# A change to a kernel

A Trainium2 kernel in Tile. Each change is traced through the code before it is run; then its result is given, and at the end why.

## The inputs

From the reference program:

~~~python
D_MODEL = 2048
BATCH = 1
SEQ = 256
DEPTH = 1
HEAD_DIM = 128
N_HEADS_TOTAL = D_MODEL // HEAD_DIM
N_DIFF_HEADS = N_HEADS_TOTAL // 2
N_MOBA_HEADS = N_HEADS_TOTAL - N_DIFF_HEADS
DIFF_SUB = HEAD_DIM // 2
DIFF_W = N_DIFF_HEADS * HEAD_DIM
MOBA_W = N_MOBA_HEADS * HEAD_DIM
MIX_W = DIFF_W + MOBA_W
IN_COLS = 3 * DIFF_W + 3 * MOBA_W
ROPE_THETA = 500000.0
ROT_FRACTION = 4
MOBA_BLOCK = 256
MOBA_TOPK = 3
MOBA_Q_CHUNK = 32
DIFF_Q_CHUNK = 128
FFN_DIM = 5632
CONV_W = 3
LN_EPS = 1e-5
RMS_EPS = 1e-5
DEEPNORM_ALPHA = (2.0 * DEPTH) ** 0.25
DEEPNORM_BETA = (8.0 * DEPTH) ** -0.25
DIFF_SCALE = DIFF_SUB ** -0.5
MOBA_SCALE = HEAD_DIM ** -0.5
kernel_name = "hymba_diffattn_moba_convffn_deepnorm"
_drawn_inputs = setup_inputs
def setup_inputs(seed: int = 0) -> dict:
    key = jax.random.key(seed)
    ks = jax.random.split(key, 16)
    f32 = jnp.float32
    x = jax.random.normal(ks[0], (BATCH, SEQ, D_MODEL), f32)
    w_in = jax.random.normal(ks[1], (DEPTH, D_MODEL, IN_COLS), f32) * D_MODEL ** -0.5
    col_scale = np.ones((IN_COLS,), np.float32)
    col_scale[2 * DIFF_W:3 * DIFF_W] = DEEPNORM_BETA
    col_scale[3 * DIFF_W + 2 * MOBA_W:] = DEEPNORM_BETA
    w_in = w_in * jnp.asarray(col_scale)
    lambda_q1 = jax.random.normal(ks[2], (DEPTH, DIFF_SUB), f32) * 0.1
    lambda_k1 = jax.random.normal(ks[3], (DEPTH, DIFF_SUB), f32) * 0.1
    lambda_q2 = jax.random.normal(ks[4], (DEPTH, DIFF_SUB), f32) * 0.1
    lambda_k2 = jax.random.normal(ks[5], (DEPTH, DIFF_SUB), f32) * 0.1
    subln_g = 1.0 + 0.02 * jax.random.normal(ks[6], (DEPTH, HEAD_DIM), f32)
    w_out = jax.random.normal(ks[7], (DEPTH, MIX_W, D_MODEL), f32) * (MIX_W ** -0.5 * DEEPNORM_BETA)
    ln1_g = 1.0 + 0.02 * jax.random.normal(ks[8], (DEPTH, D_MODEL), f32)
    ln1_b = 0.02 * jax.random.normal(ks[9], (DEPTH, D_MODEL), f32)
    w_up = jax.random.normal(ks[10], (DEPTH, D_MODEL, 2 * FFN_DIM), f32) * (D_MODEL ** -0.5 * DEEPNORM_BETA)
    conv_w = jax.random.normal(ks[11], (DEPTH, CONV_W, FFN_DIM), f32) * CONV_W ** -0.5
    conv_b = 0.02 * jax.random.normal(ks[12], (DEPTH, FFN_DIM), f32)
    w_down = jax.random.normal(ks[13], (DEPTH, FFN_DIM, D_MODEL), f32) * (FFN_DIM ** -0.5 * DEEPNORM_BETA)
    ln2_g = 1.0 + 0.02 * jax.random.normal(ks[14], (DEPTH, D_MODEL), f32)
    ln2_b = 0.02 * jax.random.normal(ks[15], (DEPTH, D_MODEL), f32)
    return {"x": x, "w_in": w_in, "lambda_q1": lambda_q1, "lambda_k1": lambda_k1,
            "lambda_q2": lambda_q2, "lambda_k2": lambda_k2, "subln_g": subln_g,
            "w_out": w_out, "ln1_g": ln1_g, "ln1_b": ln1_b, "w_up": w_up,
            "conv_w": conv_w, "conv_b": conv_b, "w_down": w_down,
            "ln2_g": ln2_g, "ln2_b": ln2_b}
def setup_inputs(seed=0):
    import zlib
    import numpy as np
    out = dict(_drawn_inputs(seed))
    spreads = {}
    factors = {'lambda_k2': 6.342,
     'subln_g': 22.26,
     'ln1_g': 7.716,
     'ln1_b': 7.487,
     'conv_b': 8.0,
     'ln2_g': 7.737,
     'ln2_b': 7.666}
    for name, (base, spread) in spreads.items():
        noise = np.random.default_rng([zlib.crc32(name.encode()), seed]).standard_normal(out[name].shape)
        drawn = base * np.exp(spread * noise) if base else spread * noise
        out[name] = __import__('jax').numpy.asarray(drawn.astype(out[name].dtype))
    for name, factor in factors.items():
        out[name] = (out[name] * factor).astype(out[name].dtype)
    return out
~~~

## The kernel

This version passes the check below. Parts that the changes do not touch are left out, as marked.

~~~python
import math
from contextlib import ExitStack
import numpy as np
import concourse.bass as bass
import concourse.tile as tile
from concourse import mybir
from concourse.masks import make_identity
from concourse._compat import with_exitstack
F32 = mybir.dt.float32
F32R = mybir.dt.float32r
AF = mybir.ActivationFunctionType
ALU = mybir.AluOpType
P = 128
D = 2048
S = 256
HD = 128
NH = 16
NDIFF = 8
# ... lines 19 to 21 left out
FT = FFN // P
# ... lines 23 to 25 left out
ALPHA = 2.0 ** 0.25
DIFF_SCALE = SUB ** -0.5
MOBA_SCALE = HD ** -0.5
LAM_INIT = 0.8 - 0.6 * math.exp(0.0)
MASKED = -3.0e38
C_G1, C_B1, C_W, C_CB, C_SG = 0, KT, 2 * KT, 2 * KT + 3 * FT, 2 * KT + 4 * FT
N_COLS = C_SG + 1
PAIRED = 2
WARM = 10
PAIRED_END = 4
PT = FT // 2
# ... lines 37 to 44 stand in the diff
    nc = tc.nc
    PE, DVE, ACT, POOL, SP = nc.tensor, nc.vector, nc.scalar, nc.gpsimd, nc.sync
    def pool(name, bufs=1, space=None):
        kw = {} if space is None else {"space": space}
        return ctx.enter_context(tc.tile_pool(name=name, bufs=bufs, **kw))
    keep = pool("keep")
    splits = pool("splits", 6)
    work = pool("work", 2)
    psum = pool("psum", 1, bass.MemoryType.PSUM)
    dram = pool("dram", 1, bass.MemoryType.DRAM)
    ctx.enter_context(tc.manual_schedule())
    bank = [psum.tile([P, 512], F32, name=f"bank{i}") for i in range(8)]
    loaded, parts, waiting = {}, {}, {}
    stream = []
    for n in range(2):
        for p in range(VP):
            stream.append(("v", p, n, None))
    for h in range(NH):
        stream.append(("q", h, 0, a["w_qk"][h, 0]))
        stream.append(("k", h, 0, a["w_qk"][h, 1]))
    for half in range(2):
        for j in range(8):
            stream.append(("o", half, j, a["w_o"][half, j]))
    for f in range(FT):
        stream.append(("g", f, 0, a["w_u"][f, 0]))
        stream.append(("u", f, 0, a["w_u"][f, 1]))
    for p in range(PT - 2, PT):
        stream.append(("d", p, 0, p))
    for j, p in enumerate((*range(PT - LATE, PT), PT - LATE - 1, *range(EARLY, PT - LATE - 1))):
        stream.append(("d", p, 1, j))
    NS = len(stream)
    first_q = 2 * VP
    first_o = next(i for i, s in enumerate(stream) if s[0] == "o")
    first_u = next(i for i, s in enumerate(stream) if s[0] == "g")
    first_d = next(i for i, s in enumerate(stream) if s[0] == "d")
    def pieces(i, half=None):
        cuts = [0, 2048] if half is None and stream[i][0] != "v" else [0, 1024, 2048]
        both = [(x, y) for x, y in zip(cuts, cuts[1:])]
        return [p for p in both if half is None or p[0] // 1024 == half]
# ... lines 84 to 86 left out
    def raw_tile(last=False):
        n = turn.pop(0)
        if not last:
            turn.append(n)
        return keep.tile([P, 2048], F32, name="raw", tag=f"raw{n}"), n
    def load_down(t, p, n):
        b = t.rearrange("p (b c) -> p b c", c=512)
        src = [a["w_d"][2 * p + k][:, n * 1024:(n + 1) * 1024].rearrange("p (b c) -> p b c", c=512) for k in range(2)]
        SP.dma_start(b[:, 0:4:3], src[0])
        SP.dma_start(b[:, 1:3], src[1])
    def load(i):
# ... lines 98 to 110 left out
        for x, y in pieces(i):
            if stream[i][0] == "v":
                _, p, n, _ = stream[i]
# ... lines 114 to 119 left out
    def by_dma(i, half):
        kind, h, _, _ = stream[i]
        return kind == "k" and h < NDIFF and half == 1
    def split(i, half, both=None):
# ... lines 124 to 126 left out
        if both is None:
            o = MOVE_AT if stream[i][0] in "vod" or i - first_u in (0, 1) else 0
            hi, lo = (splits.tile([P, 1088], F32R, name=n)[:, o:o + 1024] for n in ("hi", "lo"))
        else:
            hi, lo = both[:, half], both[:, 2 + half]
        for x, y in pieces(i, half):
# ... lines 133 to 135 left out
            if by_dma(i, half):
                ACT.activation(lo[:, s], t[:, x:y], AF.Copy, scale=-1.0)
                POOL.dma_start(lo[:, s], t[:, x:y], accum_op=ALU.add)
            ACT.activation(hi[:, s], t[:, x:y], AF.Copy)
            if not by_dma(i, half):
                DVE.tensor_tensor(lo[:, s], t[:, x:y], hi[:, s].bitcast(F32), ALU.subtract)
        parts[i, half] = (hi, lo)
    def split_hi(i, half):
# ... lines 144 to 146 left out
        hi, lo = (splits.tile([P, 1088], F32R, name=n)[:, o:o + 1024] for n in ("hi", "lo"))
        t = loaded[i] if half == 0 else loaded.pop(i)
        ACT.activation(hi, t[:, half * 1024:half * 1024 + 1024], AF.Copy)
        parts[i, half] = (hi, lo)
        waiting[i, half] = t
    def split_lo(i, half):
        if (i, half) in waiting:
            hi, lo = parts[i, half]
            t = waiting.pop((i, half))
            DVE.tensor_tensor(lo, t[:, half * 1024:half * 1024 + 1024], hi.bitcast(F32), ALU.subtract)
    def split_first(i):
        t = loaded.pop(i)
        for c in range(2):
            parts[i, c] = tuple(splits.tile([P, 1088], F32R, name=n)[:, MOVE_AT:MOVE_AT + 1024] for n in ("hi", "lo"))
        for k in range(2):
            split_x(2 * i + k, 2 * i + k + 1)
            for c in range(2):
                hi, lo = (x[:, k * 512:k * 512 + 512] for x in parts[i, c])
                src = t[:, c * 1024 + k * 512:c * 1024 + k * 512 + 512]
                ACT.activation(hi, src, AF.Copy)
                DVE.tensor_tensor(lo, src, hi.bitcast(F32), ALU.subtract)
    def weights(i, x, w):
        hi, lo = parts[i, x // 1024]
        return hi[:, x % 1024:x % 1024 + w], lo[:, x % 1024:x % 1024 + w]
    x2 = keep.tile([P, KT, 2, S], F32R, name="x2", tag="t2")
    xh, xl = x2[:, :, 0], x2[:, :, 1]
    z = keep.tile([P, 2, D], F32, name="z")
    xraw = z.rearrange("p t d -> p (t d)")
    def load_x(k0, k1):
        SP.dma_start(xraw[:, k0 * S:k1 * S], a["xT"][:, k0:k1].rearrange("p k t -> p (k t)"))
    def split_x(k0, k1):
        t = xraw[:, k0 * S:k1 * S].rearrange("p (k t) -> p k t", t=S)
        ACT.activation(xh[:, k0:k1], t, AF.Copy)
        DVE.tensor_tensor(xl[:, k0:k1], t, xh[:, k0:k1].bitcast(F32), ALU.subtract)
    cst = {}
    FOUR = {"cos_d": 0, "sin_d": 1, "mask": 2}
    def load_table(n):
        t = cst["four"][:, FOUR[n]] if n in FOUR else keep.tile([P, S], F32, name=n)
        SP.dma_start(t, a[n])
        cst[n] = t
    def load_consts():
        cst["four"] = keep.tile([P, 4, S], F32, name="four")
        for n in ("cos_d", "sin_d", "mask"):
            load_table(n)
        lam4 = cst["four"][:, 3].rearrange("p (a b) -> p a b", b=SUB)
        vec = keep.tile([P, N_COLS], F32, name="vec")
        SP.dma_start(vec, a["vecs"])
        cst["vec"] = vec
        src = a["lams"]
        SP.dma_start(lam4, bass.AP(tensor=src.tensor, offset=src.offset, ap=[[0, P], [SUB, 4], [1, SUB]]))
        ident = keep.tile([P, P], F32, name="ident")
        make_identity(nc, ident)
        cst["ident"] = ident
        half = keep.tile([P, 2], F32, name="half")
        POOL.memset(half, -0.5)
        cst["half"] = half
        cst["lam4"] = lam4
    def lambdas():
        vec, lam4 = cst["vec"], cst["lam4"]
        pr = keep.tile([P, 2, SUB], F32, name="pr", tag="sin_m")
        DVE.tensor_tensor(pr[:, 0], lam4[:, 0], lam4[:, 1], ALU.mult)
        DVE.tensor_tensor(pr[:, 1], lam4[:, 2], lam4[:, 3], ALU.mult)
        ls = keep.tile([P, 4], F32, name="ls")
        DVE.reduce_sum(ls[:, 0:2], pr, axis=mybir.AxisListType.X)
        ACT.activation(ls[:, 2:4], ls[:, 0:2], AF.Exp)
        nlam = keep.tile([P, 2], F32, name="nlam")
        DVE.tensor_tensor(nlam[:, 0:1], ls[:, 3:4], ls[:, 2:3], ALU.subtract)
        DVE.tensor_scalar(nlam[:, 1:2], nlam[:, 0:1], -LAM_INIT, None, op0=ALU.add)
        cst["nlam"] = nlam[:, 1:2]
        sg = keep.tile([P, 1], F32, name="sg")
        DVE.tensor_scalar(sg, vec[:, C_SG:C_SG + 1], 1.0 - LAM_INIT, None, op0=ALU.mult)
        cst["sg"] = sg
    def mm(out, lhsT, rhs, start, stop):
        PE.matmul(out, lhsT, rhs, start=start, stop=stop)
    def mm_feature(dst, i, t2):
        for k in range(KT):
            if k == KT // 2:
                middle(i)
            wh, wl = weights(i, k * P, P)
            mm(dst, wh, t2[:, k].rearrange("p j t -> p (j t)"), k == 0, False)
            mm(dst[:, 0:S], wl, t2[:, k, 0], False, k == KT - 1)
    def added(dst, src):
        ACT.activation(dst, src[:, S:2 * S], AF.Copy)
        DVE.tensor_tensor(dst, src[:, 0:S], dst, ALU.add)
    def mm_token(dst, i, x, ah, al, first, last):
        w = [weights(i, x + c * 512, 512) for c in range(len(dst))]
        for c, d in enumerate(dst):
            mm(d, ah, w[c][0], first, False)
        for c, d in enumerate(dst):
            mm(d, ah, w[c][1], False, False)
        for c, d in enumerate(dst):
            mm(d, al, w[c][0], False, last)
    heads = {}
    def head(j, h):
        if j not in heads:
            heads[j] = keep.tile([P, NH, S], F32R, name=("mh", "ml")[j], tag=("ma", "mb")[j])
        return heads[j][:, h]
    vals = keep.tile([P, 4, 2, 512], F32, name="val", tag="big")
    att = {}
    after = {}
    LATER = 9
    def at(step, fn, *args, rank=LATER):
        after.setdefault(step, []).append((rank, len(after.get(step, ())), fn, args))
# ... lines 250 to 262 stand in the diff
        if j == 0:
            att[h] = work.tile([P, 2, S], F32, name="m1")
        added(att[h][:, j], qk_bank(h, j))
    def rope(h):
        qk = att[h]
        if h < NDIFF:
            c, s = cst["cos_d"], cst["sin_d"]
            mask = [(j + 8) % 16 if j < 16 else j for j in range(32)]
        else:
            c, s = cst["cos_m"], cst["sin_m"]
            mask = [(j + 16) % 32 for j in range(32)]
        c, s = (t.unsqueeze(1).broadcast_to([P, 2, S]) for t in (c, s))
        sh = work.tile([P, 2, S], F32, name="sh", bufs=1)
        DVE.stream_shuffle(sh.rearrange("p j t -> p (j t)"), qk.rearrange("p j t -> p (j t)"), mask)
        DVE.tensor_tensor(qk, qk, c, ALU.mult)
        DVE.tensor_tensor(sh, sh, s, ALU.mult)
        DVE.tensor_tensor(qk, qk, sh, ALU.add)
    def products(h):
        qk = att.pop(h)
        n = 2 if h < NDIFF else 1
# ... lines 283 to 290 left out
    def scores(h):
        n = 2 if h < NDIFF else 1
        scale = DIFF_SCALE if h < NDIFF else MOBA_SCALE
        mx = work.tile([P, 4], F32, name="mx")
        nm = work.tile([P, 4], F32, name="nm")
        es = []
        for j in range(n):
            e = e_place(j)
            sb = score_banks(h)[j]
            for t, (o, w) in enumerate(((0, P), (P, 2 * P))):
                DVE.tensor_tensor_reduce(
                    e[:, o:o + w], sb[:, o:o + w], cst["mask"][:, 2 * P - w:], scale=1.0, scalar=MASKED,
                    op0=ALU.add, op1=ALU.max, accum_out=mx[:, 2 * j + t:2 * j + t + 1])
            es.append(e)
        DVE.tensor_scalar(nm[:, :2 * n], mx[:, :2 * n], -scale, None, op0=ALU.mult)
        att[h] = es, nm, scale
    def exps(h):
        es, nm, scale = att[h]
        n = len(es)
        sm = work.tile([P, 4], F32, name="sm")
# ... lines 311 to 316 left out
    def probs(h):
        es, sm = att[h]
        n = len(es)
        rs = work.tile([P, 4], F32, name="rs")
        DVE.reciprocal(rs[:, :2 * n], sm[:, :2 * n])
        if n == 2:
            DVE.tensor_scalar(rs[:, 2:4], rs[:, 2:4], cst["nlam"], None, op0=ALU.mult)
        p = es[0]
        for t, (o, w) in enumerate(((0, P), (P, 2 * P))):
            if n == 2:
                DVE.tensor_scalar(es[1][:, o:o + w], es[1][:, o:o + w], rs[:, 2 + t:3 + t], None, op0=ALU.mult)
                DVE.scalar_tensor_tensor(p[:, o:o + w], p[:, o:o + w], rs[:, t:t + 1], es[1][:, o:o + w],
                                         op0=ALU.mult, op1=ALU.add)
            else:
                DVE.tensor_scalar(p[:, o:o + w], p[:, o:o + w], rs[:, t:t + 1], None, op0=ALU.mult)
        att[h] = p
# ... lines 333 to 342 stand in the diff
        src = OB[:, S:2 * S]
        hi, lo = head(0, h), head(1, h)
        if scale is None:
            ACT.activation(hi, src, AF.Copy)
            DVE.tensor_tensor(lo, src, hi.bitcast(F32), ALU.subtract)
        else:
            ACT.activation(hi, src, AF.Copy, scale=scale)
            DVE.scalar_tensor_tensor(lo, src, scale, hi.bitcast(F32), op0=ALU.mult, op1=ALU.subtract)
    def out_diff(h):
        pt, v = att[h], vals[:, h // 4]
        c = slice((h % 4) * HD, (h % 4 + 1) * HD)
        mm(OB[:, 0:P], pt[:, 0:P], v[:, 0, c], True, True)
        mm(OB[:, P:2 * P], pt[:, P:2 * P], v[:, 0, c], True, False)
        mm(OB[:, P:2 * P], pt[:, 2 * P:3 * P], v[:, 1, c], False, True)
    def out_norm(h):
        on = work.tile([P, S], F32, name="on")
        ss = work.tile([P, 2], F32, name="ss")
        rr = work.tile([P, 2], F32, name="rr")
        for t in range(2):
            o = slice(t * P, (t + 1) * P)
            ACT.activation(on[:, o], OB[:, o], AF.Square, accum_out=ss[:, t:t + 1])
        DVE.tensor_scalar(ss, ss, 1.0 / HD, RMS_EPS, op0=ALU.mult, op1=ALU.add)
        POOL.tensor_tensor(rr, ss, cst["half"], ALU.pow)
        att[h] = on, rr
    def out_scaled(h):
        on, rr = att[h]
        for t in range(2):
            o = slice(t * P, (t + 1) * P)
            ACT.activation(on[:, o], OB[:, o], AF.Copy, scale=rr[:, t:t + 1])
        att[h] = on
    def out_diff_t(h):
        on = att.pop(h)
        for t in range(2):
            PE.transpose(OB[:, S + t * P:S + (t + 1) * P], on[:, t * P:(t + 1) * P], cst["ident"])
    def out_moba(h):
        pt, v = att.pop(h), vals[:, h // 4]
        c = slice((h % 4) * HD, (h % 4 + 1) * HD)
        mm(OB[:, S:2 * S], v[:, 0, c], pt[:, 0:S], True, False)
        mm(OB[:, S + P:2 * S], v[:, 1, c], pt[:, S:S + P], False, True)
    gb = {}
    stats = {}
    def load_gb(which, both):
        for j, n in enumerate(("g", "b")):
            t = both[:, j]
            src = a[f"ln{which}_{n}"]
            SP.dma_start(t, bass.AP(tensor=src.tensor, offset=src.offset, ap=[[0, P], [1, D]]))
            gb[n] = t
    def z_piece(t, c, src, ln, w=512, alpha=ALPHA):
        s = slice(c * w, (c + 1) * w)
        DVE.scalar_tensor_tensor(z[:, t, s], z[:, t, s], alpha, src, op0=ALU.mult, op1=ALU.add)
        if (ln, t) not in stats:
            stats[ln, t] = work.tile([P, D // w, 6], F32, name=f"st{w}")
        DVE.bn_stats(stats[ln, t][:, c], z[:, t, s])
    def ln_stats(t, ln):
        mv = work.tile([P, 2], F32, name="mv")
        ve = work.tile([P, 1], F32, name="ve")
        rstd = work.tile([P, 1], F32, name="rstd")
        DVE.bn_aggr(mv, stats[ln, t].rearrange("p c s -> p (c s)"))
        DVE.tensor_scalar(ve, mv[:, 1:2], LN_EPS, None, op0=ALU.add)
        POOL.tensor_tensor(rstd, ve, cst["half"][:, 0:1], ALU.pow)
        return mv, rstd
    kept = {}
    def act_ring():
        if "ring" not in kept:
            t = kept["ring"] = keep.tile([P, 4096], F32, name="ring", tag="mb")
            kept["raw"], kept["gb"] = t[:, 1536:3584], t[:, 3584:]
            kept["parts"], kept["sums"] = (dram.tile([PT - LATE, P, 4, S], F32R, name=n) for n in ("dparts", "dsums"))
        return kept["ring"][:, 0:1536].rearrange("p (n k t) -> p n k t", k=2, t=S)
    def act_pair(p):
        return act_ring()[:, p % 3]
    def act_spill(p):
        SP.dma_start(kept["parts"][p].bitcast(F32), side["x"].bitcast(F32))
        if p < EARLY or p in sevens:
            SP.dma_start(kept["sums"][p].bitcast(F32), side["sp"].bitcast(F32))
    def act_back(i):
        if i >= NS or stream[i][2] == 0 or stream[i][1] >= PT - LATE:
            return
        _, p, _, j = stream[i]
        if "back" not in kept:
            kept["back"] = keep.tile([P, 4, 4, S], F32R, name="back", tag="big")
        t = down_slot()[:, 14:].rearrange("p a (b t) -> p (a b) t", t=S) if i == NS - 1 else kept["back"][:, j % 4]
        POOL.dma_start(t, kept["parts"][p])
        for h in range(2):
            aparts[i, h] = t[:, 2 * h], t[:, 2 * h + 1]
        if seven(i):
            if "sback" not in kept:
                kept["sback"] = keep.tile([P, 2, 4, S], F32R, name="sback", tag="mb")
            t = kept["sback"][:, j % 2]
            POOL.dma_start(t, kept["sums"][p])
            sums[i] = [(t[:, 2 * h, k * P:(k + 1) * P], t[:, 2 * h + 1, k * P:(k + 1) * P]) for h in range(2)
                       for k in range(2)]
    def down_slot():
        if "slot" not in kept:
            kept["slot"] = keep.tile([P, 16, 512], F32R, name="slot", tag="t2")
        return kept["slot"]
    gates = {}
    def gate_in(f, g):
        vec = cst["vec"]
        gates[f] = work.tile([P, S], F32, name="gc", tag="on")
        ACT.activation(gates[f], g, AF.Identity, bias=vec[:, C_CB + f:C_CB + f + 1],
                       scale=vec[:, C_W + 2 * FT + f:C_W + 2 * FT + f + 1])
    def gate_taps(f, g):
        gc = gates[f]
        w = [cst["vec"][:, C_W + j * FT + f:C_W + j * FT + f + 1] for j in range(2)]
        DVE.scalar_tensor_tensor(gc[:, 1:], g[:, 0:S - 1], w[1], gc[:, 1:], op0=ALU.mult, op1=ALU.add)
        DVE.scalar_tensor_tensor(gc[:, 2:], g[:, 0:S - 2], w[0], gc[:, 2:], op0=ALU.mult, op1=ALU.add)
    def gate_out(f):
        ACT.activation(gates[f], gates[f], AF.Silu)
    def act_out(f, u):
        DVE.tensor_tensor(act_pair(f // 2)[:, f % 2], u, gates.pop(f), ALU.mult)
    aparts, sums = {}, {}
# ... lines 454 to 459 stand in the diff
        if "ends" not in kept:
            kept["ends"] = keep.tile([P, 6, 3 * P], F32R, name="ends", tag="e")
        n = 2 * (p - PT + LATE) + k
        hi, lo = (work.tile([P, S], F32R, name=g, tag="pt") if (p, k) == (PT - 1, 1) else
                  kept["ends"][:, 3 * j + n, 0:S] for j, g in enumerate(("ah", "al")))
        src = act_pair(p)[:, k]
        ACT.activation(hi, src, AF.Copy)
        DVE.tensor_tensor(lo, src, hi.bitcast(F32), ALU.subtract)
        for j, (kind, q, _, _) in enumerate(stream):
            if kind == "d" and q == p:
                aparts[j, k] = (hi, lo)
    gap = []
    def act_sums(i):
# ... lines 473 to 479 stand in the diff
        DVE.tensor_tensor(f[0][:, 0], a21, a11, ALU.subtract)
        DVE.tensor_tensor(f[0][:, 1], a22, a21, ALU.subtract)
        DVE.tensor_tensor(f[1][:, 0], f[0][:, 1], a11, ALU.add)
        DVE.tensor_tensor(f[1][:, 1], a12, f[1][:, 0], ALU.subtract)
        sums[i] = f
    def act_sums_split(i):
        if stream[i][0] == "d":
            return
        f = sums[i]
        out = []
        for j in range(2):
            if j == 1 and not gap:
                gap.append(work.tile([P, 8], F32, name="gap", bufs=1))
            if j == 0:
                hi, lo = (e_place(k, F32R)[:, 0:S] for k in range(2))
            else:
                hi, lo = (work.tile([P, S], F32R, name=n, tag=g) for n, g in (("wh", "pt"), ("wl", "on")))
            hi, lo = (x.rearrange("p (k t) -> p k t", t=P) for x in (hi, lo))
            ACT.activation(hi, f[j], AF.Copy)
            DVE.tensor_tensor(lo, f[j], hi.bitcast(F32), ALU.subtract)
            out += [(hi[:, k], lo[:, k]) for k in range(2)]
        sums[i] = out
    blocks = {}
    def blocks_raw(i):
        kind, p, n, _ = stream[i]
        t = loaded[i].rearrange("p (b c) -> p b c", c=512)
# ... lines 506 to 525 stand in the diff
        for j in js:
            DVE.tensor_tensor(lo[:, 3 + j], f[j % 2 if j < 2 else 0], hi[:, 3 + j].bitcast(F32), ALU.subtract)
    def blocks_whole(i):
        if stream[i][0] == "d":
            hi, lo, _ = blocks[i]
            t = raws_of.pop(i).rearrange("p (b c) -> p b c", c=512)
            ACT.activation(hi[:, 0:3], t[:, 0:3], AF.Copy)
            DVE.tensor_tensor(lo[:, 0:3], t[:, 0:3], hi[:, 0:3].bitcast(F32), ALU.subtract)
    raws_of = {}
    def blocks_sum(i, j):
        t = loaded[i].rearrange("p (b c) -> p b c", c=512)
        f = blocks[i][2]
        _, b21, b22, _ = ORDER[stream[i][0]]
        DVE.tensor_tensor(f[0], t[:, b21 if j else b22], f[0], ALU.subtract)
        if j == 1:
            raws_of[i] = loaded.pop(i)
    def blocks_hi(i, j):
        hi, _, f = blocks[i]
# ... lines 544 to 549 stand in the diff
        if key in total:
            mm(dst, lhs, rhs, n == 1, n == total[key])
    def mm_three(key, dst, lhs, rhs):
        for x, y in ((0, 0), (0, 1), (1, 0)):
            mm_count(key, dst, lhs[x], rhs[y])
    def mm_d(i, t, cs, k):
        kind, _, n, _ = stream[i]
        ts = slice(t * P, (t + 1) * P)
        ah, al = (x[:, ts] for x in aparts[i, k])
        w = [weights(i, 1024 * c + 512 * k if kind == "v" else (1536 * c if k == 0 else 512 + 512 * c), 512) for c in cs]
        for lhs, j in ((ah, 0), (ah, 1), (al, 0)):
            for c, wc in zip(cs, w):
                mm_count((kind, n, t, c), CB[t][c], lhs, wc[j])
    def mm_pair(i, c, k):
        kind, _, n, _ = stream[i]
        ah, al = aparts[i, k]
        w = weights(i, 1024 * c + 512 * k, 512)
        for lhs, j in ((ah, 0), (al, 0), (ah, 1)):
# ... lines 568 to 574 stand in the diff
        a11, a12, a22 = (h0[:, 0:P], l0[:, 0:P]), (h1[:, 0:P], l1[:, 0:P]), (h1[:, P:], l1[:, P:])
# ... lines 576 to 582 stand in the diff
            if m in then:
                then[m]()
    side, raw0 = {}, {}
    jobs = [(1, p, 4 * p + 8, 4) for p in range(EARLY)]
    for p in range(EARLY):
        jobs += [(0, p, 4 * (EARLY + p) + 8, 2), (0, EARLY + p, 4 * (EARLY + p) + 10, 2)]
    def fresh(j):
        return jobs[j][1] >= EARLY or jobs[j][0] == 1
    def by_add(j):
        return fresh(j) or jobs[j - 1][3] == 4
    def steps(u):
        for j, (_, _, first, length) in enumerate(jobs):
# ... lines 595 to 598 left out
    def down_raw(j):
        if j >= len(jobs):
            return
        n, p, _, _ = jobs[j]
        if j % 2 == 0:
            if j == 0:
                side["raw"] = raw_tile(True)
            else:
                side["raw"] = keep.tile([P, 2048], F32, name="raw", tag=f"raw{side['raw'][1]}"), side["raw"][1]
            raw0[j] = side["raw"][0]
        else:
            raw0[j] = kept["raw"]
# ... lines 611 to 613 left out
    def operands(j):
        if fresh(j):
            return side["x"], side["sp"]
        if "more" not in side:
            t = keep.tile([P, 2304], F32R, name="more", tag="e")
            side["more"] = [t[:, o:o + 1024].rearrange("p (a t) -> p a t", t=S) for o in (0, 1024)]
        return side["more"]
    def act_reload(j):
        if j >= len(jobs) or fresh(j):
            return
        for t, src in zip(operands(j), (kept["parts"], kept["sums"])):
            POOL.dma_start(t, src[jobs[j][1]])
    def down_tiles():
        side["t"] = keep.tile([P, 2, 4, 512], F32R, name="tslot", tag="ma")
        side["f"] = [work.tile([P, 512], F32, name="tf", tag="m1") for _ in range(2)]
        side["s"] = [keep.tile([P, 2, P], F32, name="sf", tag=g) for g in ("cos_m", "sin_m")]
        side["sp"] = keep.tile([P, 4, S], F32R, name="sp", tag="four")
        side["sh"], side["sl"] = shares(side["sp"])
    def shares(sp):
        return ([sp[:, 2 * j + i].rearrange("p (k t) -> p k t", t=P) for j in range(2)] for i in range(2))
    def t_hi(j, f):
        ACT.activation(side["t"][:, 0, j], f, AF.Copy)
    def t_lo(j, f):
        DVE.tensor_tensor(side["t"][:, 1, j], f, side["t"][:, 0, j].bitcast(F32), ALU.subtract)
    def s_hi(j):
        ACT.activation(side["sh"][j], side["s"][j], AF.Copy)
    def s_lo(j):
        DVE.tensor_tensor(side["sl"][j], side["s"][j], side["sh"][j].bitcast(F32), ALU.subtract)
    def down_act_sums(p):
        x, f = act_pair(p), side["s"]
        DVE.tensor_tensor(f[0], x[:, :, P:2 * P], x[:, 0].rearrange("p (t c) -> p t c", c=P), ALU.subtract)
        DVE.tensor_tensor(f[1][:, 0], f[0][:, 1], x[:, 0, 0:P], ALU.add)
        DVE.tensor_tensor(f[1][:, 1], x[:, 1, 0:P], f[1][:, 0], ALU.subtract)
    def down_products(j):
        t, r = side["t"], side["r"]
        x, sp = operands(j)
        sh, sl = shares(sp)
        n = "early" if jobs[j][0] else 0
        (s3, s1), (s2, s4) = ([(sh[j][:, k], sl[j][:, k]) for k in range(2)] for j in range(2))
        a11, a12, a22 = ((x[:, k], x[:, k + 1]) for k in (0, 2, 2))
        a11, a12, a22 = ([y[:, c:c + P] for y in b] for b, c in ((a11, 0), (a12, 0), (a22, P)))
        for m, lhs, w, b in ((5, s1, t, 0), (7, s3, t, 1), (6, s2, t, 2), (4, a22, t, 3), (1, a11, r, 0), (2, a12, r, 1),
                             (3, s4, r, 2)):
            at_ = {2: (0, 0), 3: (0, 1), 4: (1, 0)}.get(m)
            key, dst = (("d", n, m), MB[m]) if at_ is None else (("d", n, *at_), CB[at_[0]][at_[1]])
            for y, z_ in ((0, 0), (0, 1), (1, 0)):
                yield key, dst, lhs[y], w[:, z_, b]
    for kind, pairs in (("v", VP), ("d", PT)):
        for n in range(2):
            np_ = pairs - (PAIRED_END + EARLY if kind == "d" and n == 1 else 0)
            n7 = len(SEVEN[kind][n])
            for m in MB:
                total[kind, n, m] = 3 * n7
            for t in range(2):
                for c in range(2):
                    total[kind, n, t, c] = 6 * (np_ - n7) + (3 * n7 if (t, c) != (1, 1) else 0)
                    if kind == "d" and n == 1 and (t, c) != (1, 1):
# ... lines 671 to 676 stand in the diff
        load(i)
    for i in range(WARM):
        mm(bank[7], idle[:, 0:P], idle, True, True)
    for i in range(2):
        split_first(i)
        load(4 + i)
    split(2, 0)
    def begin(i):
        urgent(i)
        j = i + 2
        if j < NS and seven(j):
            blocks_raw(j)
            act_sums(j)
        elif j - 1 < NS and seven(j - 1):
# ... lines 691 to 702 left out
    def middle(i):
        urgent(i + 0.5)
        if i + 2 < NS and seven(i + 2):
            blocks_lo(i + 2, 0)
            blocks_sum(i + 2, 0)
            blocks_lo(i + 2, 1)
            act_sums_split(i + 2)
            blocks_hi(i + 2, 0)
            split(i + 3, 0)
            blocks_lo(i + 2, 2)
        elif i + 3 < NS and not seven(i + 3):
            split(i + 3, 0)
        pending(i + 0.5)
    def urgent(i):
        for _, _, fn, args in sorted((x for x in after.get(i, ()) if x[0] < LATER), key=lambda x: x[:2]):
# ... lines 718 to 722 left out
    def done(i):
        for half in range(2):
            parts.pop((i, half))
    def value(n, t, c):
        return vals[:, 2 * n + c, t]
    def v_shared(n):
        v = {(t, c): value(n, t, c) for t in range(2) for c in range(2)}
        u = work.tile([P, 512], F32, name="tf", tag="m1")
        ACT.activation(u, MB[1], AF.Copy)
        for t, c, m in ((0, 1, 5), (1, 1, 5), (0, 0, 0), (None, None, 6), (0, 1, 0), (None, None, 7), (1, 0, 0), (1, 1, 0)):
            dst = u if t is None else v[t, c]
            DVE.tensor_tensor(dst, dst, MB[m] if m else u, ALU.add)
    def v_copy(n, t, c):
        ACT.activation(value(n, t, c), CB[t][c], AF.Copy)
    def run_v(i):
        _, p, n, _ = stream[i]
        for k in range(2):
            aparts[i, k] = xh[:, 2 * p + k], xl[:, 2 * p + k]
        if i == first_q - 1:
            v_copy(1, 1, 1)
            mm_seven(i, {m: lambda tc=tc: v_copy(1, *tc) for m, tc in ((2, (0, 0)), (3, (0, 1)), (4, (1, 0)))})
            at(i + 1, v_shared, 1)
        elif seven(i):
            mm_seven(i)
        elif i < 2:
            for k in range(2):
                if k == 1:
                    middle(i)
                for c in range(2):
                    mm_pair(i, c, k)
            done(i)
        else:
            for c in range(2):
                if c == 1:
# ... lines 757 to 759 left out
                    middle(i)
                for k in range(2):
                    mm_pair(i, c, k)
            done(i)
        if i == VP - 1:
            for t in range(2):
                at(i + 1, v_copy, 0, t, 1, rank=0)
        for k in range(2):
            aparts.pop((i, k))
    def run_a(i):
        kind, h, _, _ = stream[i]
        j = "qk".index(kind)
        mm_feature(qk_bank(h, j), i, x2)
        done(i)
        if i < first_o - 1:
            at(i + 1, qk_out, h, j, rank=2)
        else:
            qk_out(h, j)
# ... lines 778 to 798 stand in the diff
            run_v(i)
        else:
            run_a(i)
        if i == 8:
            load_consts()
        if i == 11:
            lambdas()
        if i == 14:
            SP.dma_start(z, a["x"])
        if i == 14:
            load_table("cos_m")
            load_table("sin_m")
    def mm_o(i, kk, t):
        _, half, j, _ = stream[i]
        ts = slice(t * P, (t + 1) * P)
        h = 2 * j + kk
        mm_token(bank[4 * half + 2 * t:4 * half + 2 * t + 2], i, kk * 1024, head(0, h)[:, ts], head(1, h)[:, ts],
                 h == 0, h == NH - 1)
    def mm_o_columns(i, t, c):
        _, half, j, _ = stream[i]
        ts = slice(t * P, (t + 1) * P)
        for kk in range(2):
# ... lines 821 to 826 stand in the diff
        if i == last[0] - 1:
# ... lines 828 to 842 stand in the diff
    vec = cst["vec"]
    def normed(t, mv, rstd, c):
        s = slice(c * 512, (c + 1) * 512)
        DVE.tensor_scalar(z[:, t, s], z[:, t, s], mv[:, 0:1], rstd, op0=ALU.subtract, op1=ALU.mult)
    hfs = {}
    def h_transposed(t, c):
        b = bank[c + 4 * (t == 1 and c > 1)]
        hf = work.tile([P, 4, P], F32, name="hf", tag="m1")
        for kk in range(4):
            k = 4 * c + kk
            PE.transpose(b[:, kk * P:(kk + 1) * P], z[:, t, k * P:(k + 1) * P], cst["ident"])
        for kk in range(4):
            k = 4 * c + kk
            ACT.activation(hf[:, kk], b[:, kk * P:(kk + 1) * P], AF.Identity, scale=vec[:, C_G1 + k:C_G1 + k + 1],
                           bias=vec[:, C_B1 + k:C_B1 + k + 1])
        hfs[t, c] = hf
        if t == 0 and c > 0:
            ACT.activation(hh[:, 4 * c:4 * c + 4, t * P:(t + 1) * P], hf, AF.Copy)
# ... lines 861 to 863 left out
        hi = hh[:, 4 * c:4 * c + 4, ts]
# ... lines 865 to 867 left out
    def mm_first(t, c):
        ts = slice(t * P, (t + 1) * P)
        for kk in range(4):
            k = 4 * c + kk
            wh, wl = weights(first_u + k // 8, k % 8 * S, S)
            dst = bank[4 + t][:, 0:S]
            mm(dst, hh[:, k, ts], wh, k == 0, False)
            mm(dst, hh[:, k, ts], wl, False, False)
            mm(dst, hl[:, k, ts], wh, False, k == KT - 1)
    first_g = {}
    def first_out(t):
        u = work.tile([P, S], F32, name="u0", tag="pt")
        ACT.activation(u, bank[4 + t][:, 0:S], AF.Copy)
        first_g[t] = u
    def first_t(t):
        u = first_g.pop(t)
        for j in range(2):
            o = j * S + t * P
            PE.transpose(bank[0][:, o:o + P], u[:, j * P:(j + 1) * P], cst["ident"])
    split(first_u, 1)
    for j in range(4, 6):
# ... lines 889 to 904 stand in the diff
    mm_o_columns(last[1], 1, 1)
# ... lines 906 to 912 stand in the diff
    h_transposed(0, 3)
    mm_first(0, 0)
    normed(1, mv, rstd, 0)
    h_split(0, 2)
    normed(1, mv, rstd, 1)
    mm_first(0, 1)
    h_transposed(1, 0)
    h_split(0, 3)
    mm_first(0, 2)
    normed(1, mv, rstd, 2)
    h_transposed(1, 1)
# ... lines 924 to 940 left out
    for j in range(2):
        split(first_u + 3, j)
        done(first_u + j)
    load(first_u + 7)
    split(first_u + 4, 0)
    def load_piece(r):
        c, j = divmod(r, 2)
        src = a["ln1_g" if j == 0 else "ln1_b"]
        SP.dma_start(kept["gb"], bass.AP(tensor=src.tensor, offset=src.offset + c * 512, ap=[[0, P], [1, 512]]))
    def h_piece(r, t):
        c, j = divmod(r, 2)
        y = z[:, t, c * 512:(c + 1) * 512]
        if j == 0:
            DVE.scalar_tensor_tensor(y, y, ALPHA, kept["gb"], op0=ALU.mult, op1=ALU.mult)
        else:
            DVE.scalar_tensor_tensor(y, kept["gb"], ALPHA, y, op0=ALU.mult, op1=ALU.add)
    halves = {}
    def up_copy(i):
        t = work.tile([P, 2, S], F32, name="ub", tag="sh", bufs=1)
        ACT.activation(t.rearrange("p j t -> p (j t)"), up_bank(i), AF.Copy)
        halves[i] = t
    def up_bank(i):
        j = i - first_u
        return bank[j if j < 8 else 3]
    def up_sum(i):
        u = halves[i]
        DVE.tensor_tensor(u[:, 0], u[:, 0], u[:, 1], ALU.add)
        return u[:, 0]
    def up_products(i):
        dst = up_bank(i)
        for k in range(KT):
# ... lines 972 to 975 left out
            mm(dst, wh, h2[:, k].rearrange("p j t -> p (j t)"), k == 0, False)
            mm(dst[:, 0:S], wl, h2[:, k, 0], False, k == KT - 1)
    def cuts(j, u):
        _, _, first, length = jobs[j]
        c = (0, 9, 21) if length == 2 else (0, 5, 10, 15, 21)
        return c[u - first], c[u - first + 1]
    def z_add(n, t, c, src):
        s = slice((2 * n + c) * 512, (2 * n + c + 1) * 512)
        DVE.tensor_tensor(z[:, t, s], z[:, t, s], src, ALU.add)
    def shared_out(n, part):
        if part == 0:
            kept["u"] = work.tile([P, 512], F32, name="u", tag="sh", bufs=1)
        u = kept["u"]
        if part == 0:
            ACT.activation(u, MB[1], AF.Copy)
            z_add(n, 0, 1, MB[5])
            z_add(n, 1, 1, MB[5])
            z_add(n, 0, 0, u)
            DVE.tensor_tensor(u, MB[6], u, ALU.add)
        else:
            z_add(n, 0, 1, u)
            DVE.tensor_tensor(u, MB[7], u, ALU.add)
# ... lines 998 to 1001 left out
    def early_out(part):
        u = kept["gb"]
        if part == 0:
            z_add(1, 0, 1, MB[5])
            z_add(1, 1, 1, MB[5])
            ACT.activation(u, MB[6], AF.Copy)
            z_add(1, 0, 1, MB[6])
        elif part == 1:
            DVE.tensor_tensor(u, MB[7], u, ALU.add)
            z_add(1, 1, 0, u)
            z_add(1, 1, 1, u)
            z_add(1, 1, 0, CB[1][0])
# ... lines 1014 to 1166 left out
    def mm_d_end(j):
        for i in last:
            for k in range(2):
                wh, wl = weights(i, 1536 - 512 * k + j * 256, 256)
                ah, al = (x[:, P:2 * P] for x in aparts[i, k])
                dst = MB[5 + j][:, 0:256]
# ... lines 1173 to 1175 left out
    for part in range(2):
        at(first_d + LATE + part, shared_out, 0, part)
    for i in range(first_d, NS - PAIRED_END):
        begin(i)
        _, p, n, j = stream[i]
        if i == last[0] - 1:
            act_back(last[3])
            ends = (down_slot()[:, 0:8].rearrange("p (a b) c -> p a (b c)", b=2),
                    keep.tile([P, 4, 1024], F32R, name="end", tag="mb"))
# ... lines 1185 to 1362 left out
~~~

## The check

Each version is built for the chip and then run in the instruction-level simulator with its race detector on. The run must end, and the outputs must be finite and agree with the reference within bounds. A version can fail by a data race, a semaphore race, a deadlock, NaN or inf, wrong values, a read of memory that it has not written, or a refusal by the build. The simulator fills memory that was never written with NaN and refuses most reads of bytes that still belong to an earlier tile. Tile gives a tile its slot at its first write; tiles of one tag take their slots in the order in which the code first writes them, while other ready work may be reordered; a deadlock over slots is found when the kernel is built. The race detector takes semaphore waits and drains, with what follows from them, as order. Queue order serves between TensorE's matmuls and transposes, except in the row-tile case below; on another engine it does not order a compute instruction's write after an earlier compute instruction's read, whatever the distance. It also counts as data races, when nothing orders them, two engines on one PSUM bank and 32-partition quadrant, reads included; two matmuls from different row tiles of one tiling mode into one bank and quadrant; and two Pool instructions in which different Q7 cores both read or both write the same 16 partitions, the cores being counted from each operand's start partition. A wait on an engine's compute instruction covers its earlier compute instructions. Most reads of SBUF or PSUM bytes last written under another tensor's name are refused, padding included.

## Change 1, to the kernel above

~~~diff
--- before.py
+++ after.py
@@ -37,8 +37,8 @@
 VP = KT // 2
 LATE = 2
 EARLY = 10
-SEVEN = {"v": ((), range(1, 8, 3)), "d": (range(PT - LATE), (4,))}
-ORDER = {"v": (1, 0, 2, 3), "d": (0, 1, 2, 3)}
+SEVEN = {"v": ((), range(1, 8, 3)), "d": (range(PT - LATE), (4,)), "o": ((5,), (3,))}
+ORDER = {"v": (1, 0, 2, 3), "d": (0, 1, 2, 3), "o": (2, 0, 1, 3)}
 MOVE_AT = 8
 @with_exitstack
 def hymba_layer(ctx: ExitStack, tc: tile.TileContext, a: dict):
@@ -250,13 +250,16 @@
     e_tile, e_count = {}, [0, 0]
     def e_place(j, dtype=F32):
         if dtype not in e_tile:
+            e_tile.clear()
             e_tile[dtype] = keep.tile([P, 6, 3 * P], dtype, name="e", tag="e")
         n = e_count[j] % 3
         e_count[j] += 1
         return e_tile[dtype][:, 3 * j + n]
     def score_banks(h):
         return (bank[2], bank[3]) if h < NDIFF and h % 2 else (bank[4], bank[5])
-    TB, OB = bank[6], bank[7]
+    OB = bank[7]
+    def probs_bank(h):
+        return bank[5 if h == NDIFF else 6]
     def qk_bank(h, j):
         return bank[3 if h == j == 0 else (j + 1) % 2]
     def qk_out(h, j):
@@ -333,10 +336,10 @@
     def probs_t(h):
         p = att[h]
         for j in range(3):
-            PE.transpose(TB[:, j * P:(j + 1) * P], p[:, j * P:(j + 1) * P], cst["ident"])
+            PE.transpose(probs_bank(h)[:, j * P:(j + 1) * P], p[:, j * P:(j + 1) * P], cst["ident"])
     def probs_out(h):
         pt = work.tile([P, 3 * P], F32, name="pt")
-        ACT.activation(pt, TB[:, 0:3 * P], AF.Copy)
+        ACT.activation(pt, probs_bank(h)[:, 0:3 * P], AF.Copy)
         att[h] = pt
     def mixed(h, scale):
         scale = cst["sg"] if scale else None
@@ -454,6 +457,8 @@
     sevens = [p for kind, p, n, j in stream if (kind, n) == ("d", 1) and j in SEVEN["d"][1]]
     def seven(i):
         kind, p, n, j = stream[i]
+        if kind == "o":
+            return n in SEVEN["o"][p]
         return kind in SEVEN and (j if kind == "d" else p) in SEVEN[kind][n] and (kind, n) != ("d", 0)
     def split_act(i, k):
         _, p, n, _ = stream[i]
@@ -473,7 +478,15 @@
         kind, p, _, _ = stream[i]
         if kind == "d":
             return
-        x = [xraw[:, k * S:(k + 1) * S] for k in (2 * p + 1, 2 * p)]
+        if kind == "o":
+            j = 2 * stream[i][2]
+            if "hraw" not in kept:
+                kept["hraw"] = keep.tile([P, 4, S], F32, name="hraw", tag="four")
+            x = kept["hraw"][:, 0:2]
+            DVE.tensor_tensor(x, heads[0][:, j:j + 2].bitcast(F32), heads[1][:, j:j + 2].bitcast(F32), ALU.add)
+            x = [x[:, k] for k in (1, 0)]
+        else:
+            x = [xraw[:, k * S:(k + 1) * S] for k in (2 * p + 1, 2 * p)]
         f = work.tile([P, 2, 2, P], F32, name="vf", tag="sh", bufs=1)
         f = [f[:, 0], f[:, 1]]
         a11, a21, a12, a22 = (x[k][:, t * P:(t + 1) * P] for k in range(2) for t in range(2))
@@ -506,20 +519,24 @@
         if kind == "d":
             slot = down_slot()
             hi, lo = slot[:, 0:7], slot[:, 7:14]
+        elif kind == "o":
+            if "oslot" not in kept:
+                kept["oslot"] = keep.tile([P, 16, 512], F32R, name="oslot", tag="t2")
+            hi, lo = kept["oslot"][:, 0:7], kept["oslot"][:, 7:14]
         else:
             lo = keep.tile([P, 7, 512], F32R, name="vlo", tag="ma")
             hi = keep.tile([P, 7, 512], F32R, name="vhi", tag="mb")
         b11, _, b22, b12 = ORDER[kind]
         f = [work.tile([P, 512], F32, name="tf", tag="m1") for _ in range(2)]
         blocks[i] = (hi, lo, f)
-        if kind == "v":
+        if kind in "vo":
             ACT.activation(lo[:, 0:3], t[:, 0:3], AF.Copy, scale=-1.0)
             POOL.dma_start(lo[:, 0:3], t[:, 0:3], accum_op=ALU.add)
         DVE.tensor_tensor(f[0], t[:, b11], t[:, b12], ALU.subtract)
         DVE.tensor_tensor(f[1], t[:, b12], t[:, b22], ALU.add)
         for j in range(2):
             ACT.activation(hi[:, 3 + j], f[j], AF.Copy)
-        if kind == "v":
+        if kind in "vo":
             ACT.activation(hi[:, 0:3], t[:, 0:3], AF.Copy)
     def blocks_lo(i, *js):
         hi, lo, f = blocks[i]
@@ -544,6 +561,7 @@
         ACT.activation(hi[:, 5 + j], f[0], AF.Copy)
     CB = ((bank[0], bank[1]), (bank[2], bank[3]))
     MB = {1: bank[4], 5: bank[5], 6: bank[6], 7: bank[7]}
+    MO = ({1: bank[7], 5: bank[5], 6: bank[6], 7: bank[4]}, {1: bank[3], 5: bank[0], 6: bank[2], 7: bank[1]})
     counts, total = {}, {}
     def mm_count(key, dst, lhs, rhs):
         n = counts[key] = counts.get(key, 0) + 1
@@ -568,7 +586,11 @@
             for t in range(2):
                 mm_count((kind, n, t, c), CB[t][c], lhs[:, t * P:(t + 1) * P], w[j])
     def mm_seven(i, then={}):
-        kind, _, n, _ = stream[i]
+        kind, p, n, _ = stream[i]
+        cb, mb = CB, MB
+        if kind == "o":
+            n, mb = p, MO[p]
+            cb = [[bank[4 * p + 2 * t + c] for c in range(2)] for t in range(2)]
         hi, lo, _ = blocks.pop(i)
         s3, s1, s2, s4 = sums.pop(i)
         (h0, l0), (h1, l1) = (aparts[i, k] for k in ((0, 1) if kind == "d" else (1, 0)))
@@ -576,7 +598,7 @@
         b11, b21, b22, _ = ORDER[kind]
         for m, lhs, b in ((5, s1, 3), (7, s3, 4), (6, s2, 5), (4, a22, 6), (1, a11, b11), (2, a12, b21), (3, s4, b22)):
             t, c = {2: (0, 0), 3: (0, 1), 4: (1, 0)}.get(m, (None, None))
-            key, dst = ((kind, n, m), MB[m]) if t is None else ((kind, n, t, c), CB[t][c])
+            key, dst = ((kind, n, m), mb[m]) if t is None else ((kind, n, t, c), cb[t][c])
             if m == 4:
                 middle(i)
             mm_three(key, dst, lhs, (hi[:, b], lo[:, b]))
@@ -671,6 +693,12 @@
                         total[kind, n, t, c] += 6 * PAIRED_END
     for m in (*MB, (0, 0), (0, 1), (1, 0)):
         total[("d", "early", m) if m in MB else ("d", "early", *m)] = 3 * EARLY
+    for n in range(2):
+        for m in MO[n]:
+            total["o", n, m] = 3 * len(SEVEN["o"][n])
+        for t in range(2):
+            for c in range(2):
+                counts["o", n, t, c], total["o", n, t, c] = 1, 1 << 20
     idle = keep.tile([P, 512], mybir.dt.bfloat16, name="idle", tag="cos_m")
     DVE.memset(idle, 0.0)
     for i in range(4):
@@ -778,21 +806,22 @@
         if kind == "q":
             return
         at(i + 1, rope, h, rank=2)
-        at(i + 2 if h < NDIFF and h % 2 else i + 4, products, h, rank=1 + h % 2)
-        at(i + 4, scores, h, rank=3)
-        at(i + 4.5, exps, h)
-        at(i + 5, probs, h, rank=0)
-        at(i + 5.5, probs_t, h, rank=0)
-        at(i + 5.5, probs_out, h, rank=0)
+        at(i + 4 if h < NDIFF and h % 2 == 0 else i + 2, products, h, rank=1 + h % 2)
+        i += 2 if h < NDIFF else 0
+        at(i + 2, scores, h, rank=3)
+        at(i + 2.5, exps, h)
+        at(i + 3, probs, h, rank=0)
+        at(i + 3.5, probs_t, h, rank=0)
+        at(i + 3.5, probs_out, h, rank=0)
         if h < NDIFF:
-            at(i + 6, out_diff, h, rank=0)
-            at(i + 6, out_norm, h, rank=1)
-            at(i + 6.5, out_scaled, h, rank=1)
-            at(i + 7, out_diff_t, h, rank=0)
-            at(i + 7, mixed, h, True, rank=3)
-        else:
-            at(i + 6, out_moba, h, rank=0)
-            at(i + 6, mixed, h, False, rank=3)
+            at(i + 4, out_diff, h, rank=0)
+            at(i + 4, out_norm, h, rank=1)
+            at(i + 4.5, out_scaled, h, rank=1)
+            at(i + 5, out_diff_t, h, rank=0)
+            at(i + 5, mixed, h, True, rank=3)
+        else:
+            at(i + 4, out_moba, h, rank=0)
+            at(i + 4, mixed, h, False, rank=3)
     for i in range(first_o):
         begin(i)
         if i < first_q:
@@ -821,6 +850,20 @@
             h = 2 * j + kk
             mm_token([bank[4 * half + 2 * t + c]], i, (kk * 2 + c) * 512, head(0, h)[:, ts], head(1, h)[:, ts],
                      h == 0, h == NH - 1)
+    def o_shared(n, part):
+        if part == 0:
+            kept["ou"] = [work.tile([P, 512], F32, name="tf", tag="m1") for _ in range(2)]
+            kept["ou"].append(work.tile([P, 512], F32, name="u", tag="sh", bufs=1))
+        a, b, c = kept["ou"]
+        if part == 0:
+            ACT.activation(a, MO[n][1], AF.Copy)
+            DVE.tensor_tensor(b, MO[n][6], a, ALU.add)
+            DVE.tensor_tensor(c, MO[n][7], b, ALU.add)
+        adds = (((0, 1, MO[n][5], ALPHA), (1, 1, MO[n][5], ALPHA), (0, 0, a, ALPHA)) if part == 0 else
+                ((0, 1, b, 1.0), (1, 0, c, ALPHA), (1, 1, c, 1.0)))
+        for t, c, src, alpha in adds:
+            y = z[:, t, (2 * n + c) * 512:(2 * n + c + 1) * 512]
+            DVE.scalar_tensor_tensor(y, y, alpha, src, op0=ALU.mult, op1=ALU.add)
     last = range(first_u - PAIRED, first_u)
     for i in range(first_o, last[0]):
         begin(i)
@@ -828,15 +871,24 @@
             both = keep.tile([P, 4, 1024], F32R, name="both", tag="big")
             split(first_u + 1, 0, both)
             split(first_u + 1, 1, both)
-        mm_o(i, 0, 1)
-        mm_o(i, 0, 0)
-        middle(i)
-        mm_o(i, 1, 1)
-        mm_o(i, 1, 0)
-        done(i)
-        if first_o + 8 <= i < first_o + 12:
-            n = i - first_o - 8
-            at(i + 1, z_piece, n // 2, n % 2, bank[n], 1)
+        if seven(i):
+            for kk in range(2):
+                aparts[i, kk] = head(0, 2 * stream[i][2] + kk), head(1, 2 * stream[i][2] + kk)
+            mm_seven(i)
+        else:
+            mm_o(i, 0, 1)
+            mm_o(i, 0, 0)
+            middle(i)
+            mm_o(i, 1, 1)
+            mm_o(i, 1, 0)
+            done(i)
+        n, j = stream[i][1:3]
+        if j == SEVEN["o"][n][-1]:
+            for part in range(2):
+                at(i + 1 + part / 2, o_shared, n, part, rank=0)
+        if i == first_o + 8:
+            for n in range(4):
+                at(first_o + 9 + n // 2, z_piece, n // 2, n % 2, bank[n], 1, 512, 1.0)
     assert not [k for k in after if k <= last[0]], after
     h2 = keep.tile([P, KT, 2, S], F32R, name="h2", tag="t2")
     hh, hl = h2[:, :, 0], h2[:, :, 1]
@@ -889,16 +941,16 @@
         load(first_u + j)
     for i in last:
         mm_o_columns(i, 0, 0)
-    z_piece(0, 2, bank[4], 1)
+    z_piece(0, 2, bank[4], 1, 512, 1.0)
     for i in last:
         mm_o_columns(i, 0, 1)
-    z_piece(0, 3, bank[5], 1)
+    z_piece(0, 3, bank[5], 1, 512, 1.0)
     mv, rstd = ln_stats(0, 1)
     for i in last:
         mm_o_columns(i, 1, 0)
     for c in range(4):
         normed(0, mv, rstd, c)
-    z_piece(1, 2, bank[6], 1)
+    z_piece(1, 2, bank[6], 1, 512, 1.0)
     mm_o_columns(last[0], 1, 1)
     h_transposed(0, 0)
     h_transposed(0, 1)
@@ -906,7 +958,7 @@
     for i in last:
         done(i)
     h_split(0, 0)
-    z_piece(1, 3, bank[7], 1)
+    z_piece(1, 3, bank[7], 1, 512, 1.0)
     h_transposed(0, 2)
     mv, rstd = ln_stats(1, 1)
     h_split(0, 1)
~~~

### Trace

1. Hunks in order.
 - SEVEN/ORDER: "o" gets seven-product steps at half 0 j=5 and half 1 j=3, with block order (2,0,1,3).
 - `e_place`: clears `e_tile` on a dtype change (tag "e").
 - TB becomes `probs_bank(h)`: bank 5 for h=8, otherwise bank 6.
 - `seven`: an "o" branch.
 - `act_sums`: `hraw` on tag "four", built from the heads.
 - `blocks_raw`: `oslot` on tag "t2", and the v path of negate plus accumulating DMA.
 - `MO`: PSUM banks for the shared products of each half. `mm_seven` uses them; totals and preset counts are added.
 - `run_a`: MoBA steps come two earlier.
 - `o_shared`: tags m1 and sh; it adds into z.
 - Main o loop: calls `mm_seven`, schedules `o_shared`, moves the half 0 `z_piece` calls to first_o+9 and +10, and passes alpha 1.0.

2. Are the indices right? Stream "o" is `("o", half, j, ...)`, so `p`=half and `n`=j, and `n in SEVEN["o"][p]` selects i=first_o+5 and i=first_o+11. In `mm_o_columns` the weight column is `(kk * 2 + c) * 512`, so block = 2kk+c. For v, `1024 * c + 512 * k` gives block = 2c+k, and ORDER v (1,0,2,3) reads b11=(k1,c0), b21=(k0,c0), b22=(k0,c1), b12=(k1,c1). The same four under 2kk+c are 2, 0, 1, 3. That equals the new ORDER. The whole blocks used are 2, 0, 1, all inside `hi[:, 0:3]`. Operands: `aparts` is taken in order (1,0), so a11 is the odd head, and `x = [x[:, k] for k in (1, 0)]` puts the odd head first too. Consistent.

3. Does the combination add up? `v_shared` does: P5 into (0,1) and (1,1); u=P1 into (0,0); u+P6 into (0,1); then +P7 into (1,0) and (1,1). In `o_shared`, a=P1, b=P6+a, c=P7+b. Part 0 adds P5 to (0,1) and (1,1) and a to (0,0); part 1 adds b to (0,1) and c to (1,0) and (1,1). Same sums. ALPHA: (0,1), (1,1), (0,0) get it in part 0 and (1,0) in part 1, once each; the others have 1.0, and every later `z_piece` of layer norm 1 passes 1.0. The loop name `c` shadows the tile `c`, but `adds` is already built. `a` shadows the dict only inside the function. Each DVE instruction has one PSUM input, as the Trainium skill's PSUM page requires.

4. Accumulate flags. Preset `counts` of 1 and a total of 1<<20 mean P2, P3 and P4 run with start False and stop False on banks 4*half+2t+c. Those banks were opened by `mm_o` at h==0, and h==15 closes them. In half 1 the close is in `mm_o_columns`. Keys ("o", n, m) have total 3*1=3: start on the first, stop on the third. The shared products of half 0 are in banks 7, 5, 6, 4, disjoint from banks 0-3; those of half 1 are in 3, 0, 2, 1, disjoint from 4-7. So no first matmul clears bits of an open group, which the skill's PSUM page says would silently overwrite.

5. Are the borrowed banks free? Half 0, at first_o+5: the last attention head is h=15, k at first_o-1. Products and scores are at first_o+1 (bank 4), `probs_t` at +2.5 (bank 6), and `out_moba` and `mixed` at +3 (bank 7). All precede. `o_shared` part 0 reads all four at +6; half 1 starts banks 4-7 at +8. Half 1, at +11: banks 0-3 are read by `z_piece` at +9 (n=0,1) and +10 (n=2,3), before +11. Part 0 at +12 empties them, before `h_transposed`. Keys +6.5 and +12.5 are met by `urgent(i + 0.5)` in `middle`, inside the loop's range, which ends at first_o+13. The assertion on `after` finds nothing late from these, given that the queue lines (partly left out) remove entries as they run.

6. The seam of h=7 and h=8, steps counted from first_q. h=7: k at 15, products 17, scores 19, `probs_t` 20.5, `out_diff` 21, `out_scaled` 21.5, `out_diff_t` and `mixed` 22. h=8: k at 17, products and scores 19, `probs_t` 20.5, `out_moba` and `mixed` 21. Both transpose at 20.5: bank 6 against bank 5. Bank 5 was last read by scores(6) at 17, and a MoBA head has n=1. What `products` writes exactly is left out. At 21 both use OB: `out_diff(7)` was queued first, rank 0, and closes its groups in columns 0:256; `out_moba(8)` then starts in 256:512. Starting clears bits, not data, so h=7's results stay. `mixed(8)` at 21 reads 256:512 before `out_diff_t(7)` overwrites it at 22. Values hold.

7. Slots at that seam. `m1`, two slots: at 17, products(6) has rank 1, and products(7) rank 2 was queued at run 15, ahead of `qk_out(8,0)` queued at run 16. So both old tiles are read before the third is written. At 19 products(8) rank 1 precedes `qk_out(9,0)` rank 2. `pt`: heads 7 and 8 hold the two slots, and pt(6) ended at 19. `e`: j=0 places rotate over three, and h=9 at 21 retakes h=6's place, last read at 18.5. No cycle.

8. Does `e_tile.clear()` matter? Without it the F32R tile of the v phase would be reused after an F32 tile took tag "e". Now v gives F32R, the heads a new F32 tile, and `act_sums_split` at the middle of first_o+3 a new F32R tile. The last F32 read is `probs_t(15)` at +2.5. At +9.5 the dtype is unchanged and the same tile serves. Later "ends" and "more" are new names written before reading.

9. `hraw` on "four" (4×256 fp32, same size): first written at begin(first_o+3); the mask's last read is scores(15) at first_o+1, and cos_d ended with head 7. Heads 10 and 11 exist by then: h=11's `mixed` is at first_q+27, before first_o. For i=+11, heads 6 and 7 are long done. `sp` takes the tag later in `down_tiles`.

10. `oslot` on "t2" (16×512×4 = 32 KiB, equal to x2): x2's last read is the feature matmul at first_o-1, and the first oslot write is at begin(first_o+3). The second fill at begin(+9) follows the reads at +5. `h2` is first written after the loop. Slices 0:7 and 7:14 are filled by `blocks_raw`, `blocks_hi` and `blocks_lo` before use; the calls in begin for `seven(j - 1)` are left out, but they serve v with the same functions. The accumulating DMA is issued from GpSimd, as the skill's DMA page requires, and is SBUF to SBUF; Tile tracks its completion.

11. `sh` (one slot): rope(15) at first_o, vf at +3 read in that middle, u at +6 and +6.5, vf at +9, u at +12. Sequential. `m1`: tf pairs at +3, +6, +9, +12, each after the previous pair's use; `hf` later. `wh`/`wl` on pt/on: written at +3.5 after `out_moba(15)` at +3, read at +5. bn_stats for half 0 run at +9 and +10, after `o_shared` at +6.5; half 1's run after the loop. No partial statistics.

12. Weighing: indices, signs, ALPHA, bank loans and slot orders all close on printed lines. What stays unseen includes begin's finishing branch and any remaining use of `TB` in omitted lines. The riskiest new access is the shared products of half 0 in banks 4-7, closed by `out_moba` at `i + 4` = first_o+3 and by `o_shared` at first_o+6 before half 1 opens at +8. The forecast is a pass.

Verdict before the run: it passes the check (chance of passing: 83 in 100).

### Result

The version passed the check. It also gave the right result on a Trainium2 chip.

## Why change 1 passed

A near version deadlocked:

~~~text
DeadlockException: Deadlock detected!
Tile e_1081 (needed by I-1082, InstCustomDveAnt from kernel.py::303) is waiting for a slot of tag 'e' (without tag= or offset=, a tile's tag is its name) of pool 'keep' (bufs=1); all of that tag's slots are held by e_451.
Tile raw_1153 (needed by I-1154, InstDMACopy from kernel.py::119) is waiting for a slot of tag 'raw0' of pool 'keep' (bufs=1); all of that tag's slots are held by raw_935.
If the tiles on a line above must be live at the same time, raise bufs= for their tag or give some of them another tag.
  line 1410, in kernel: with tile.TileContext(nc) as tc:
~~~

From that version to this one:

~~~diff
--- before.py
+++ after.py
@@ -251,4 +251,5 @@
     def e_place(j, dtype=F32):
         if dtype not in e_tile:
+            e_tile.clear()
             e_tile[dtype] = keep.tile([P, 6, 3 * P], dtype, name="e", tag="e")
         n = e_count[j] % 3
~~~

The easiest place to break is tag "e" in pool `keep`, which has one slot. `e_place` caches one tile per dtype. The v steps' `act_sums_split` takes the `F32R` tile, the heads' `scores` then takes an `F32` tile, and the change adds a third user: `act_sums_split` on the o steps asks for `F32R` again, after the heads.

With `e_tile.clear()` that third request creates a new tile. The v tile's last access is then in the v phase, so its slot can pass to the heads' tile, and after the last `probs_t` to the o tile.

The near version differs only by that line. There the cache still holds the v tile, so the o steps' accesses belong to it, and it cannot be released before them. The heads' tile needs the slot earlier in code order. The message shows this: `e_1081` waits on tag 'e', held by `e_451`. Line 303 of that version is the `tensor_tensor_reduce` in `scores`, so `e_1081` is the heads' `F32` tile; the only other tile named `e` that its cache makes is the `F32R` one of the v phase, so that is `e_451`. The line about `raw_1153` is likely a consequence, since loads behind the blocked work also wait for slots.

The deciding rule comes from the code (`bufs=1`, one cache entry per dtype) and the message: a held slot is not handed on while its tile has uses still to come.

The trace in hindsight. Step 8 decided it: it names the three successive "e" tiles and says that without the clear the v tile "would be reused after an F32 tile took tag "e"". It stops short of calling that a slot deadlock, which the near run shows. Its positions recount: last `probs_t` at first_o+2.5, new tile at first_o+3.5.

On recount only a remark in step 3 is inexact: it gives each DVE instruction one PSUM input, but the adds of `a`, `b` and `c` into `z` have none. The rule is at most one, so its conclusion stands. Step 12 ranks the bank loans above this slot; those close on the printed lines.

Step 10 rested on the unseen branch of `begin`, step 6 on the unseen body of `products`, step 5 partly on unseen queue lines. Step 12's doubts about `begin` and a leftover `TB` are settled by the pass, and the chip run gave the right result.

To carry over. When a dtype-keyed cache of tiles on a one-slot tag gains a later user of an earlier dtype, check that the old entry is dropped on each switch; otherwise the old tile's life spans the tile between, and where its later uses cannot be reordered ahead of that tile (as here, under `tc.manual_schedule()`) the build deadlocks.
